# Rebased semaphore counts, with initial increments and shifted waits, in the dense, attention, indexer and FFN stages

A Trainium2 kernel in raw Bass, reviewed for correctness before it was run.

## The reference

~~~python
import jax, jax.numpy as jnp
from jax import lax
import numpy as np
D_MODEL = 1024
BATCH = 1
SEQ = 1024
DEPTH = 2
HEAD_DIM = 64
N_HEADS = D_MODEL // HEAD_DIM
N_HEADS_A = N_HEADS // 2
N_HEADS_B = N_HEADS - N_HEADS_A
N_HEADS_C = N_HEADS
IDX_HEADS = 16
IDX_DIM = 64
TOPK_MAX = 256
DIL_PATTERNS = ((128, 1), (512, 4), (2048, 16))
Q_BLOCK = 128
D_FF = 2816
CONV_WIDTH = 3
P_DIM = 256
ROPE_THETA = 10000.0
EPS = 1e-6
N_EVEN = (DEPTH + 1) // 2
N_ODD = DEPTH // 2
EVEN_SPLITS = (N_HEADS_A * HEAD_DIM,) * 3 + (N_HEADS_A,) + (N_HEADS_B * HEAD_DIM,) * 3 + (IDX_HEADS * IDX_DIM, IDX_DIM, IDX_HEADS)
WIN_EVEN = int(sum(EVEN_SPLITS))
WIN_ODD = 3 * N_HEADS_C * HEAD_DIM
kernel_name = "fox_dsa_dilated_hybrid_trunk"
def rmsnorm(x, g):
    xf = x.astype(jnp.float32)
    y = xf * lax.rsqrt(jnp.mean(xf * xf, axis=-1, keepdims=True) + EPS)
    return (y * g.astype(jnp.float32)).astype(x.dtype)
def rope(x, pos):
    half = x.shape[-1] // 2
    inv_freq = ROPE_THETA ** (-jnp.arange(half, dtype=jnp.float32) / half)
    ang = pos.astype(jnp.float32)[:, None] * inv_freq[None, :]
    cos = jnp.cos(ang)[None, :, None, :]
    sin = jnp.sin(ang)[None, :, None, :]
    xf = x.astype(jnp.float32)
    x1, x2 = xf[..., :half], xf[..., half:]
    return jnp.concatenate([x1 * cos - x2 * sin, x2 * cos + x1 * sin], axis=-1).astype(x.dtype)
def fox_attention(q, k, v, log_f):
    B, S, H, D = q.shape
    scale = D ** -0.5
    c = jnp.cumsum(log_f, axis=1).transpose(0, 2, 1)
    kpos = jnp.arange(S)
    def block(i):
        t0 = i * Q_BLOCK
        qb = lax.dynamic_slice_in_dim(q, t0, Q_BLOCK, axis=1)
        cb = lax.dynamic_slice_in_dim(c, t0, Q_BLOCK, axis=2)
        s = jnp.einsum('bqhd,bkhd->bhqk', qb, k, preferred_element_type=jnp.float32) * scale
        s = s + cb[..., :, None] - c[..., None, :]
        qpos = t0 + jnp.arange(Q_BLOCK)
        causal = kpos[None, :] <= qpos[:, None]
        prob = jax.nn.softmax(jnp.where(causal[None, None], s, -jnp.inf), axis=-1)
        return jnp.einsum('bhqk,bkhd->bqhd', prob.astype(v.dtype), v)
    out = lax.map(block, jnp.arange(S // Q_BLOCK))
    return out.transpose(1, 0, 2, 3, 4).reshape(B, S, H, D)
def dsa_attention(q, k, v, q_idx, k_idx, w_idx, topk):
    B, S, H, D = q.shape
    scale = D ** -0.5
    kpos = jnp.arange(S)
    gather = jax.vmap(lambda arr, idx: arr[idx])
    def block(i):
        t0 = i * Q_BLOCK
        qpos = t0 + jnp.arange(Q_BLOCK)
        qi = lax.dynamic_slice_in_dim(q_idx, t0, Q_BLOCK, axis=1)
        wi = lax.dynamic_slice_in_dim(w_idx, t0, Q_BLOCK, axis=1).astype(jnp.float32)
        qb = lax.dynamic_slice_in_dim(q, t0, Q_BLOCK, axis=1)
        logits = jnp.einsum('bqhd,bkd->bqhk', qi, k_idx, preferred_element_type=jnp.float32)
        score = jnp.einsum('bqh,bqhk->bqk', wi, jax.nn.relu(logits))
        visible = kpos[None, :] <= qpos[:, None]
        score = jnp.where(visible[None], score, -jnp.inf)
        _, sel = lax.top_k(score, topk)
        valid = sel <= qpos[None, :, None]
        ks = gather(k, sel)
        vs = gather(v, sel)
        s = jnp.einsum('bqhd,bqkhd->bhqk', qb, ks, preferred_element_type=jnp.float32) * scale
        s = jnp.where(valid[:, None], s, -jnp.inf)
        prob = jax.nn.softmax(s, axis=-1)
        return jnp.einsum('bhqk,bqkhd->bqhd', prob.astype(v.dtype), vs)
    out = lax.map(block, jnp.arange(S // Q_BLOCK))
    return out.transpose(1, 0, 2, 3, 4).reshape(B, S, H, D)
def dilated_window(q, k, v, window, dil):
    B, S, H, D = q.shape
    span = window // dil
    unit = dil * Q_BLOCK
    s_pad = -(-S // unit) * unit
    n_chunk = s_pad // unit
    scale = D ** -0.5
    def to_sub(x):
        x = jnp.pad(x, ((0, 0), (0, s_pad - S), (0, 0), (0, 0)))
        x = x.reshape(B, s_pad // dil, dil, H, D).transpose(0, 2, 1, 3, 4)
        return x.reshape(B, dil, n_chunk, Q_BLOCK, H, D)
    def with_prev(x):
        prev = jnp.pad(x, ((0, 0), (0, 0), (1, 0), (0, 0), (0, 0), (0, 0)))[:, :, :-1]
        return jnp.concatenate([prev, x], axis=3)
    qs = to_sub(q)
    kk = with_prev(to_sub(k))
    vv = with_prev(to_sub(v))
    s = jnp.einsum('brcqhd,brckhd->brchqk', qs, kk, preferred_element_type=jnp.float32) * scale
    qi = jnp.arange(Q_BLOCK)[:, None]
    kj = jnp.arange(2 * Q_BLOCK)[None, :]
    dist = qi + Q_BLOCK - kj
    band = (dist >= 0) & (dist <= span)
    before_start = (jnp.arange(n_chunk) == 0)[:, None, None] & (kj < Q_BLOCK)[None]
    mask = band[None] & ~before_start
    s = jnp.where(mask[None, None, :, None], s, -jnp.inf)
    m = jnp.max(s, axis=-1, keepdims=True)
    e = jnp.exp(s - m)
    den = jnp.sum(e, axis=-1)
    o = jnp.einsum('brchqk,brckhd->brcqhd', e, vv.astype(jnp.float32)) / den.transpose(0, 1, 2, 4, 3)[..., None]
    lse = (m[..., 0] + jnp.log(den)).transpose(0, 1, 2, 4, 3)
    o = o.reshape(B, dil, s_pad // dil, H, D).transpose(0, 2, 1, 3, 4).reshape(B, s_pad, H, D)[:, :S]
    lse = lse.reshape(B, dil, s_pad // dil, H).transpose(0, 2, 1, 3).reshape(B, s_pad, H)[:, :S]
    return o, lse
def dilated_attention(q, k, v):
    outs, lses = [], []
    for window, dil in DIL_PATTERNS:
        o, lse = dilated_window(q, k, v, window, dil)
        outs.append(o)
        lses.append(lse)
    alpha = jax.nn.softmax(jnp.stack(lses, axis=0), axis=0)
    return jnp.einsum('pbsh,pbshd->bshd', alpha, jnp.stack(outs, axis=0)).astype(q.dtype)
def even_mixer(h, w_in, b_f, qn_a, kn_a, qn_b, kn_b, w_out):
    B, S, _ = h.shape
    pos = jnp.arange(S)
    topk = min(TOPK_MAX, S // 4)
    proj = h @ w_in
    cuts = [int(c) for c in np.cumsum(EVEN_SPLITS)[:-1]]
    qa, ka, va, fa, qb, kb, vb, qi, ki, wi = jnp.split(proj, cuts, axis=-1)
    heads = lambda t, n: t.reshape(B, S, n, HEAD_DIM)
    qa = rmsnorm(heads(qa, N_HEADS_A), qn_a)
    ka = rmsnorm(heads(ka, N_HEADS_A), kn_a)
    log_f = jax.nn.log_sigmoid(fa.astype(jnp.float32) + b_f.astype(jnp.float32))
    out_a = fox_attention(qa, ka, heads(va, N_HEADS_A), log_f)
    qb = rope(rmsnorm(heads(qb, N_HEADS_B), qn_b), pos)
    kb = rope(rmsnorm(heads(kb, N_HEADS_B), kn_b), pos)
    qi = rope(qi.reshape(B, S, IDX_HEADS, IDX_DIM), pos) * (IDX_DIM ** -0.5)
    ki = rope(ki[:, :, None, :], pos)[:, :, 0, :]
    wi = wi * (IDX_HEADS ** -0.5)
    out_b = dsa_attention(qb, kb, heads(vb, N_HEADS_B), qi, ki, wi, topk)
    merged = jnp.concatenate([out_a.reshape(B, S, -1), out_b.reshape(B, S, -1)], axis=-1)
    return merged @ w_out
def odd_mixer(h, w_in, qn_c, kn_c, w_out):
    B, S, _ = h.shape
    pos = jnp.arange(S)
    q, k, v = jnp.split(h @ w_in, 3, axis=-1)
    q = rope(rmsnorm(q.reshape(B, S, N_HEADS_C, HEAD_DIM), qn_c), pos)
    k = rope(rmsnorm(k.reshape(B, S, N_HEADS_C, HEAD_DIM), kn_c), pos)
    v = v.reshape(B, S, N_HEADS_C, HEAD_DIM)
    return dilated_attention(q, k, v).reshape(B, S, -1) @ w_out
def causal_dwconv(x, w, b):
    c = x.shape[-1]
    y = lax.conv_general_dilated(x, w[:, None, :].astype(x.dtype), window_strides=(1,),
                                 padding=[(CONV_WIDTH - 1, 0)],
                                 dimension_numbers=('NWC', 'WIO', 'NWC'),
                                 feature_group_count=c)
    return y + b
def conv_ffn(h, w_gate, w_up, conv_w, conv_b, w_down):
    g = causal_dwconv(h @ w_gate, conv_w, conv_b)
    return (jax.nn.gelu(g) * (h @ w_up)) @ w_down
def setup_inputs(seed: int = 0) -> dict:
    key = jax.random.key(seed)
    ks = jax.random.split(key, 24)
    f32 = jnp.float32
    nrm = lambda k, shape, sc: jax.random.normal(k, shape, f32) * sc
    gain = lambda k, shape: 1.0 + 0.05 * jax.random.normal(k, shape, f32)
    return {
        "x": nrm(ks[0], (BATCH, SEQ, D_MODEL), 1.0),
        "p": nrm(ks[1], (DEPTH, BATCH, SEQ, P_DIM), 1.0),
        "norm_mix": gain(ks[2], (DEPTH, D_MODEL)),
        "w_in_even": nrm(ks[3], (N_EVEN, D_MODEL, WIN_EVEN), D_MODEL ** -0.5),
        "b_forget": 3.0 + 0.5 * jax.random.normal(ks[4], (N_EVEN, N_HEADS_A), f32),
        "q_norm_a": gain(ks[5], (N_EVEN, HEAD_DIM)),
        "k_norm_a": gain(ks[6], (N_EVEN, HEAD_DIM)),
        "q_norm_b": gain(ks[7], (N_EVEN, HEAD_DIM)),
        "k_norm_b": gain(ks[8], (N_EVEN, HEAD_DIM)),
        "w_in_odd": nrm(ks[9], (N_ODD, D_MODEL, WIN_ODD), D_MODEL ** -0.5),
        "q_norm_c": gain(ks[10], (N_ODD, HEAD_DIM)),
        "k_norm_c": gain(ks[11], (N_ODD, HEAD_DIM)),
        "w_out": nrm(ks[12], (DEPTH, D_MODEL, D_MODEL), 0.5 * D_MODEL ** -0.5),
        "norm_ffn": gain(ks[13], (DEPTH, D_MODEL)),
        "w_gate": nrm(ks[14], (DEPTH, D_MODEL, D_FF), D_MODEL ** -0.5),
        "w_up": nrm(ks[15], (DEPTH, D_MODEL, D_FF), D_MODEL ** -0.5),
        "conv_w": nrm(ks[16], (DEPTH, CONV_WIDTH, D_FF), CONV_WIDTH ** -0.5),
        "conv_b": nrm(ks[17], (DEPTH, D_FF), 0.02),
        "w_down": nrm(ks[18], (DEPTH, D_FF, D_MODEL), 0.5 * D_FF ** -0.5),
        "norm_ple": gain(ks[19], (DEPTH, D_MODEL)),
        "w_ple_gate": nrm(ks[20], (DEPTH, D_MODEL, D_MODEL), D_MODEL ** -0.5),
        "w_ple_proj": nrm(ks[21], (DEPTH, P_DIM, D_MODEL), 0.5 * P_DIM ** -0.5),
    }
def reference(x, p, norm_mix, w_in_even, b_forget, q_norm_a, k_norm_a, q_norm_b, k_norm_b,
              w_in_odd, q_norm_c, k_norm_c, w_out, norm_ffn, w_gate, w_up, conv_w, conv_b,
              w_down, norm_ple, w_ple_gate, w_ple_proj):
    for i in range(DEPTH):
        h = rmsnorm(x, norm_mix[i])
        j = i // 2
        if i % 2 == 0:
            x = x + even_mixer(h, w_in_even[j], b_forget[j], q_norm_a[j], k_norm_a[j],
                               q_norm_b[j], k_norm_b[j], w_out[i])
        else:
            x = x + odd_mixer(h, w_in_odd[j], q_norm_c[j], k_norm_c[j], w_out[i])
        h = rmsnorm(x, norm_ffn[i])
        x = x + conv_ffn(h, w_gate[i], w_up[i], conv_w[i], conv_b[i], w_down[i])
        gate = jax.nn.sigmoid(rmsnorm(x, norm_ple[i]) @ w_ple_gate[i])
        x = x + gate * (p[i] @ w_ple_proj[i])
    return x
_drawn_inputs = setup_inputs
def setup_inputs(seed=0):
    import zlib
    import numpy as np
    out = dict(_drawn_inputs(seed))
    spreads = {}
    factors = {'norm_mix': 4.154,
     'q_norm_a': 8.0,
     'k_norm_a': 8.0,
     'q_norm_b': 8.0,
     'k_norm_b': 8.0,
     'q_norm_c': 8.0,
     'k_norm_c': 8.0,
     'conv_b': 6.852,
     'norm_ple': 8.0}
    for name, (base, spread) in spreads.items():
        noise = np.random.default_rng([zlib.crc32(name.encode()), seed]).standard_normal(out[name].shape)
        drawn = base * np.exp(spread * noise) if base else spread * noise
        out[name] = __import__('jax').numpy.asarray(drawn.astype(out[name].dtype))
    for name, factor in factors.items():
        out[name] = (out[name] * factor).astype(out[name].dtype)
    return out
~~~

## The kernel before

This version passed the check below.

Parts that the change does not touch are left out, as marked.

~~~python
from contextlib import ExitStack
import numpy as np
import concourse.bass as bass
from concourse import mybir
ALU = mybir.AluOpType
ACT = mybir.ActivationFunctionType
AX_X = mybir.AxisListType.X
F32 = mybir.dt.float32
F32R = mybir.dt.float32r
I32 = mybir.dt.int32
P = 128
D = 1024
SEQ = 1024
NT = SEQ // P
KD = D // P
HD = 64
FF = 2816
NFB = FF // P
PD = 256
IDXH = 16
TOPK = 256
TSEL = TOPK // P
EPS = 1e-6
NEG = -1e30
DIL = ((128, 1), (512, 4), (2048, 16))
SCALE = HD ** -0.5
QA, KA, VA, QB, KB_, VB, QI = (512 * n for n in range(7))
TAIL = 4096
F_AT, KI_AT, WI_AT = TAIL, TAIL + 8, TAIL + 72
TAILW = 88
EVEN_SRC = [0, 512, 1024, 1544, 2056, 2568, 3080, 3592]
# ... lines 32 to 52 left out
class Stage:
# ... lines 54 to 61 left out
    def sb(self, name, shape, dt=F32):
        return self.ctx.enter_context(self.nc.sbuf_tensor(f"{self.name}_{name}", shape, dt))
    def ps(self, name, shape, dt=F32):
        return self.ctx.enter_context(self.nc.psum_tensor(f"{self.name}_{name}", shape, dt))
    def sem(self, name):
        self.used.append(self.nc.alloc_semaphore(f"{self.name}_{name}"))
# ... lines 68 to 74 left out
def transpose_stage(nc, name, src, hi, lo, ident, kb, gain=None):
# ... lines 76 to 79 left out
    with Stage(nc, name) as st:
# ... lines 81 to 90 left out
        def bank(t, h):
            return nbank * (t % 2) + h
        if gain is not None:
            @block.sync
            def _(sp):
# ... lines 96 to 104 left out
        def _(act):
            if gain is not None:
                for t in range(NT):
                    if t:
# ... lines 109 to 116 left out
        def _(dve):
            def make(t):
                if t >= 2:
                    dve.wait_ge(turned, nbank * (t - 1))
                if gain is None:
                    dve.tensor_copy(xn[:, t % 2, :], src[:, t, :]).then_inc(xn_ready, 1)
                else:
                    dve.scalar_tensor_tensor(xn[:, t % 2, :], src[:, t, :], rstd[:, t:t + 1], g[:],
                                             ALU.mult, ALU.mult).then_inc(xn_ready, 1)
            if gain is not None:
                dve.wait_ge(squares, NT)
                dve.tensor_scalar(ss[:], ss[:], 1.0 / width, EPS, ALU.mult, ALU.add).then_inc(mean, 1)
# ... lines 129 to 150 left out
def dense_stage(nc, name, hi, lo, pieces, strip_w, chunks=2, store=None, resid=None, stats=None,
                loop=0, tails=0):
    S = len(pieces)
    kc = KD // chunks
    widths = [strip_w] * (S - 1) + [tails or strip_w]
    NB = 4
    stat_strips = stats.shape[2] * HD // strip_w if stats is not None else 0
    with Stage(nc, name) as st:
        raw = st.sb("raw", [P, 2, kc, strip_w])
        w_hi = st.sb("w_hi", [P, 2, KD, strip_w], F32R)
        w_lo = st.sb("w_lo", [P, 2, KD, strip_w], F32R)
        out = st.sb("out", [P, 2, strip_w]) if store is not None else None
        sq = st.sb("sq", [P, strip_w]) if stats is not None else None
        acc = st.ps("acc", [P, NB, 512])
        raw_in = [st.sem(f"raw_in{b}") for b in range(2)]
        hi_ready, lo_ready, strip_done, filled, bank_free = (st.sem(n) for n in ("hi_ready", "lo_ready", "strip_done", "filled", "bank_free"))
        copied, squared, summed = (st.sem(n) for n in ("copied", "squared", "summed"))
        stored = [st.sem(f"stored{b}") for b in range(2)]
        block = st.block()
        def strips(engine, body):
# ... lines 171 to 174 left out
            for s in range(2 * loop, S):
                body(s, s % 2, widths[s], widths[s + 1] if s + 1 < S else None)
        @block.sync
        def _(sp):
            def load(s, c):
                n = chunks * s + c
                if n >= 2:
                    sp.wait_ge(lo_ready, n - 1)
                for col, w in pieces[s]:
                    sp.dma_start(raw[:, n % 2, :, col:col + w.shape[1]],
                                 w[c * kc * P:(c + 1) * kc * P, :].rearrange("(k p) n -> p k n", p=P)).then_inc(raw_in[n % 2], 16)
            for c in range(chunks):
                load(0, c)
            for s in range(S):
                if s + 1 < S:
                    for c in range(chunks):
                        load(s + 1, c)
                if store is not None:
                    for t in range(NT):
                        u = NT * s + t
                        sp.wait_ge(copied, u + 1)
                        sp.dma_start(store[t * P:(t + 1) * P, s * strip_w:s * strip_w + widths[s]],
                                     out[:, t % 2, 0:widths[s]]).then_inc(stored[t % 2], 16)
            if store is not None:
                for b in range(2):
                    sp.wait_ge(stored[b], 16 * (NT // 2) * S)
        landed = {}
        for s in range(S):
            for c in range(chunks):
                n = chunks * s + c
                landed[n] = landed.get(n - 2, 0) + 16 * len(pieces[s])
        def arrival(s, c):
            if isinstance(s, int):
                return landed[chunks * s + c]
            return 16 * (s * (chunks // 2) + c // 2 + 1)
        @block.scalar
        def _(act):
            def split(s, b, w):
                for c in range(chunks):
                    act.wait_ge(raw_in[c % 2], arrival(s, c))
                    if not isinstance(s, int) or s >= 2:
                        act.wait_ge(strip_done, s - 1)
                    act.activation(w_hi[:, b, c * kc:(c + 1) * kc, 0:w], raw[:, c % 2, :, 0:w], ACT.Copy).then_inc(hi_ready, 1)
            def body(s, b, w, w_next):
                if w_next:
                    split(s + 1, 1 - b, w_next)
                if store is not None:
                    for t in range(NT):
                        act.wait_ge(filled, NT * s + t + 1)
                        if not isinstance(s, int) or NT * s + t >= 2:
                            act.wait_ge(stored[t % 2], (s * (NT // 2) + t // 2) * 16)
                        if stats is not None:
                            seen = NT * s + t if not isinstance(s, int) else min(NT * s + t, NT * stat_strips + 1)
                            act.wait_ge(squared, seen)
                        act.activation(out[:, t % 2, 0:w], acc[:, t % NB, 0:w], ACT.Copy).then_inc(copied, 1)
                        act.wait_ge(copied, NT * s + t + 1)
                        act.sem_inc(bank_free, 1)
            split(0, 0, widths[0])
            strips(act, body)
        @block.vector
        def _(dve):
            def split(s, b, w):
# ... lines 237 to 240 left out
            def body(s, b, w, w_next):
                if w_next:
                    split(s + 1, 1 - b, w_next)
                for t in range(NT):
                    if resid is not None:
                        dve.wait_ge(filled, NT * s + t + 1)
                        cols = resid[:, t, bass.ds(s * strip_w, w)]
                        dve.tensor_tensor(cols, acc[:, t % NB, 0:w], cols, ALU.add).then_inc(bank_free, 1)
                    if stats is not None and (not isinstance(s, int) or s < stat_strips):
                        u = NT * s + t
                        dve.wait_ge(copied, u + 1)
                        dve.wait_ge(summed, u)
                        dve.tensor_tensor(sq[:, 0:w], out[:, t % 2, 0:w], out[:, t % 2, 0:w], ALU.mult).then_inc(squared, 1)
                        dve.wait_ge(squared, u + 2)
                        g = w // HD
                        dve.tensor_reduce(stats[:, t, bass.ds(s * (strip_w // HD), g)],
                                          sq[:, 0:g * HD].rearrange("p (g d) -> p g d", d=HD), AX_X, ALU.add).then_inc(summed, 1)
            if stats is not None:
                dve.sem_inc(squared, 1)
            split(0, 0, widths[0])
            strips(dve, body)
        @block.tensor
        def _(pe):
            def body(s, b, w, w_next):
                for t in range(NT):
                    pe.wait_ge(bank_free, NT * s + t + 1)
                    for k in range(KD):
                        if t == 0 and k % kc == 0:
                            pe.wait_ge(lo_ready, chunks * s + k // kc + 1)
                        mm = mm3(pe, acc[:, t % NB, 0:w], hi[:, k, t * P:(t + 1) * P], lo[:, k, t * P:(t + 1) * P],
                                 w_hi[:, b, k, 0:w], w_lo[:, b, k, 0:w], k == 0, k == KD - 1)
                    mm.then_inc(filled, 1)
                pe.wait_ge(filled, NT * (s + 1))
                pe.sem_inc(strip_done, 1)
            pe.sem_inc(bank_free, NB)
            strips(pe, body)
def rstd_stage(nc, name, stats):
    n = stats.shape[1] * stats.shape[2]
    flat = stats[:, :, :].rearrange("p t g -> p (t g)")
    with Stage(nc, name) as st:
        half = st.sb("half", [P, n])
        step = st.sem("step")
        block = st.block()
        @block.gpsimd
        def _(pool):
# ... lines 286 to 290 left out
def attention_stage(nc, name, proj, q_at, k_at, v_at, nh, rope, q_gain, k_gain, rstd, q_grp, k_grp,
                    masks, decay, merged, m_at, ident):
    AUG = 4 if decay is not None else 0
    with Stage(nc, name) as st:
# ... lines 295 to 306 left out
        kl = st.sb("kl", [P, 2, SEQ], F32R)
        qaug = st.sb("qaug", [P, 2, SEQ], F32R) if AUG else None
        kaug = st.sb("kaug", [P, 2, SEQ], F32R) if AUG else None
        p = st.sb("p", [P, 2, SEQ])
        pt = st.sb("pt", [P, 2, NT, P])
# ... lines 312 to 321 left out
        (pool_step, raw_free, stage_ready, stage_free, turned, hi_done, lo_done) = (
            st.sem(n) for n in ("pool_step", "raw_free", "stage_ready", "stage_free", "turned", "hi_done", "lo_done"))
        (s_done, max_done, exp_done, ta_done, tb_done, ea_done, eb_done, pv_done, rden_ready, norm_done) = (
            st.sem(n) for n in ("s_done", "max_done", "exp_done", "ta_done", "tb_done", "ea_done", "eb_done",
                                "pv_done", "rden", "norm_done"))
        seen, turn_seen = st.sem("seen"), st.sem("turn_seen")
        block = st.block()
        LOOP = nh // 2 - 1
# ... lines 330 to 336 left out
        def _(sp):
            sp.dma_start(v[:], proj[:, v_at:v_at + nh * HD].rearrange("(t p) c -> p t c", p=P)).then_inc(v_in, 16)
            for i, g in enumerate((q_gain, k_gain)):
                sp.dma_start(gains[:, i, :], g.partition_broadcast(P)).then_inc(tab_in, 16)
            if rope is not None:
                for i in range(2):
                    sp.dma_start(cs[:, i, :, :], rope[i].rearrange("(t p) c -> p t c", p=P)).then_inc(tab_in, 16)
# ... lines 344 to 363 left out
        def _(pool):
            steps = [0]
            def link(ins):
                ins.then_inc(pool_step, 1)
                steps[0] += 1
            n_tab = 2 + (2 if rope is not None else 0)
            pool.wait_ge(tab_in, 16 * n_tab)
            if rope is not None:
                half = HD // 2
                for i in range(2):
# ... lines 374 to 378 left out
            base = steps[0]
            per_head = 6 if rope is not None else 6
            def body(h, b, more):
                at = [0]
# ... lines 383 to 391 left out
                settle()
                pool.sem_inc(raw_free, 1)
                pool.wait_ge(stage_free, 4 * h + 4)
                if rope is None:
                    for i in range(2):
                        go(pool.tensor_tensor(stage[:, b, i, :, 0:HD], xn[:, i, :, :],
                                              gains[:, i:i + 1, :].to_broadcast([P, NT, HD]), ALU.mult))
                        rows = decay[:, :, bass.ds(h * 2 + i, 1), :].rearrange("p t o c -> p t (o c)")
                        go(pool.tensor_copy(stage[:, b, i, :, HD:HD + AUG], rows))
                else:
                    half = HD // 2
                    flat = lambda x: x[:, :, :, :].rearrange("p i t d -> p (i t) d")
# ... lines 404 to 408 left out
                settle()
                pool.sem_inc(stage_ready, 1)
            with pool.Fori(0, nh // 2) as j:
                for b in range(2):
# ... lines 413 to 416 left out
        def _(act):
# ... lines 418 to 428 left out
            def body(h, b, more):
                for t in range(NT):
                    u = h * NT + t
                    n = min(t + 1, 4)
                    act.wait_ge(ta_done, u + 1)
                    act.activation(pt[:, t % 2, 0:n, :], ps_pt[:, 0, 0:n * P].rearrange("p (k q) -> p k q", q=P),
                                   ACT.Copy).then_inc(ea_done, 1)
                    if t < 4 and more:
                        hi_part(h + 1, 1 - b, t)
                    if t + 2 < NT or more:
                        if t >= 4:
                            act.wait_ge(tb_done, h * 4 + (t - 3))
                        act.wait_ge(norm_done, u)
                        exps(u + 2, (t + 2) % NT, b)
            for n in range(4):
                hi_part(0, 0, n)
            for t in range(2):
                exps(t, t, 0)
            heads(act, body)
        @block.vector
        def _(dve):
            def lo_part(h, b, n):
                i, half = n // 2, n % 2
                cols = slice(half * 512, half * 512 + 512)
                dve.wait_ge(hi_done, 4 * h + n + 1)
                if i == 0:
                    dve.tensor_tensor(q2[HD:P, b, cols], ps_t[0:HD, :], q2[0:HD, b, cols].bitcast(F32), ALU.subtract).then_inc(lo_done, 1)
                else:
                    dve.tensor_tensor(kl[0:HD, b, cols], ps_t[0:HD, :], kh[0:HD, b, cols].bitcast(F32), ALU.subtract).then_inc(lo_done, 1)
            def row_max(u, t):
                dve.wait_ge(s_done, u + 1)
                dve.sem_inc(seen, 1)
                s = ps_s[:, t % 2, 0:(t + 1) * P]
                dve.tensor_tensor_reduce(s, s, masks[t], -SCALE, 1e38, ALU.add, ALU.min,
                                         nmax[:, t % 2:t % 2 + 1]).then_inc(max_done, 1)
            def body(h, b, more):
                for t in range(NT):
                    u = h * NT + t
                    if t >= 4:
                        dve.wait_ge(tb_done, h * 4 + (t - 3))
                        dve.tensor_copy(pt[:, t % 2, 4:t + 1, :], ps_pt[:, 1, 0:(t - 3) * P].rearrange("p (k q) -> p k q", q=P)).then_inc(eb_done, 1)
                    if t < 4 and more:
                        lo_part(h + 1, 1 - b, t)
                    if t + 2 < NT or more:
                        row_max(u + 2, (t + 2) % NT)
                    dve.wait_ge(pv_done, u + 1)
                    dve.reciprocal(rden[:, t % 2:t % 2 + 1], den[:, t % 4:t % 4 + 1]).then_inc(rden_ready, 1)
                    dve.wait_ge(rden_ready, u + 1)
                    dve.tensor_scalar(merged[:, t, bass.ds(h * HD + m_at, HD)], ps_o[:, 0:HD], rden[:, t % 2:t % 2 + 1],
                                      None, ALU.mult).then_inc(norm_done, 1)
            for n in range(4):
                lo_part(0, 0, n)
            for t in range(2):
                row_max(t, t)
            heads(dve, body)
        @block.tensor
        def _(pe):
            def turn(h, b, n):
                i, half = n // 2, n % 2
                if n == 0:
                    pe.wait_ge(stage_ready, h + 1)
                if not isinstance(h, int) or 4 * h + n >= 1:
                    pe.wait_ge(lo_done, 4 * h + n)
                pe.sem_inc(turn_seen, 1)
                for k in range(4):
                    mm = pe.transpose(ps_t[0:HD + AUG, k * P:(k + 1) * P], stage[:, b, i, half * 4 + k, :], ident)
                mm.then_inc(turned, 1)
                pe.wait_ge(turned, 4 * h + n + 1)
                pe.sem_inc(stage_free, 1)
            def logits(h, t, b):
                for at in range(0, (t + 1) * P, 512):
                    end = min(at + 512, (t + 1) * P)
                    s = ps_s[:, t % 2, at:end]
                    q = q2[:, b, t * P:(t + 1) * P]
                    if AUG:
                        pe.matmul(s, qaug[HD:HD + AUG, b, t * P:(t + 1) * P], kaug[HD:HD + AUG, b, at:end], start=True, stop=False)
                    pe.matmul(s, q, kl[:, b, at:end], start=not AUG, stop=False)
                    mm = pe.matmul(s, q, kh[:, b, at:end], start=False, stop=True)
                mm.then_inc(s_done, 1)
            def head_ready(h, b):
                pe.wait_ge(dup_in[b], (h - b) * 16 + 32)
            def body(h, b, more):
                for t in range(NT):
                    u = h * NT + t
                    pe.wait_ge(exp_done, u + 1)
                    if not isinstance(h, int) or u >= 1:
                        pe.wait_ge(ea_done, u)
                    for k in range(min(t + 1, 4)):
                        mm = pe.transpose(ps_pt[:, 0, k * P:(k + 1) * P], p[:, t % 2, k * P:(k + 1) * P], ident)
                    mm.then_inc(ta_done, 1)
                    if t >= 4:
                        pe.wait_ge(eb_done, h * 4 + (t - 4))
                        for k in range(4, t + 1):
                            mm = pe.transpose(ps_pt[:, 1, (k - 4) * P:(k - 3) * P], p[:, t % 2, k * P:(k + 1) * P], ident)
                        mm.then_inc(tb_done, 1)
                    if t < 4 and more:
                        turn(h + 1, 1 - b, t)
                    if t + 2 < NT:
                        logits(h, t + 2, b)
                    elif more:
                        if t + 2 == NT:
                            head_ready(h + 1, 1 - b)
                        logits(h + 1, t + 2 - NT, 1 - b)
                    pe.wait_ge(ea_done, u + 1)
                    if t >= 4:
                        pe.wait_ge(eb_done, h * 4 + (t - 3))
                    if not isinstance(h, int) or u >= 1:
                        pe.wait_ge(norm_done, u)
                    for k in range(t + 1):
                        mm = pe.matmul(ps_o[:, 0:HD], pt[:, t % 2, k, :], v[:, k, bass.ds(h * HD, HD)],
                                       start=(k == 0), stop=(k == t))
                    mm.then_inc(pv_done, 1)
            pe.sem_inc(stage_free, 8)
            for n in range(4):
                turn(0, 0, n)
            head_ready(0, 0)
            logits(0, 0, 0)
# ... lines 546 to 548 left out
def decay_stage(nc, name, proj, b_forget, square, decay, nh):
    with Stage(nc, name) as st:
# ... lines 551 to 566 left out
        def _(dve):
# ... lines 568 to 574 left out
            dve.wait_ge(astep, 3)
            link(dve.scalar_tensor_tensor(lf[:], f[:], 0.0, a[:], ALU.min, ALU.subtract))
            dve.wait_ge(sums, 1)
            link(dve.tensor_scalar(c[:], ps[:], 1.0 / SCALE, None, ALU.mult))
# ... lines 579 to 603 left out
SELW = sel_at(NT)
NSEL = NT - TSEL
def indexer_stage(nc, name, proj, rope, score, ident):
    T0 = TSEL
    QW = NSEL * P
    with Stage(nc, name) as st:
# ... lines 610 to 623 left out
        raw_in = [st.sem(f"raw_in{b}") for b in range(2)]
        (dup_in, pool_step, raw_free, stage_ready, stage_free, turned, hi_done, lo_done, s_done, relu_done, acc_done, zeroed, s_free) = (
            st.sem(n) for n in ("dup_in", "pool_step", "raw_free", "stage_ready", "stage_free", "turned", "hi_done",
                                "lo_done", "s_done", "relu_done", "acc_done", "zeroed", "s_free"))
        seen = st.sem("seen")
        block = st.block()
        LOOP = IDXH // 2 - 1
        SC = HD ** -0.5 * IDXH ** -0.5
# ... lines 632 to 657 left out
        def _(pool):
# ... lines 659 to 668 left out
            rotate(stage[:, 1, :, :], ki[:], 0, NT, lambda k: pool.wait_ge(pool_step, k))
            pool.sem_inc(stage_ready, 1)
            with pool.Fori(0, IDXH // 2) as j:
                for b in range(2):
# ... lines 673 to 675 left out
                    rotate(stage[:, b, 0:NSEL, :], raw[:, b, :, :], T0, NSEL,
                           lambda k: pool.wait_ge(pool_step, h * 4 + (4 + k)))
                    pool.sem_inc(raw_free, 1)
                    pool.sem_inc(stage_ready, 1)
        halves = [(0, 4), (4, NSEL)]
        @block.scalar
        def _(act):
            def hi_part(h, b, n):
                lo_t, hi_t = halves[n]
                act.wait_ge(turned, h * 2 + (3 + n))
                act.activation(q2[0:HD, b, lo_t * P:hi_t * P], ps_t[0:HD, n, 0:(hi_t - lo_t) * P], ACT.Copy).then_inc(hi_done, 1)
            def body(h, b, more):
                for t in range(T0, NT):
                    u = h * NSEL + (t - T0)
                    act.wait_ge(s_done, u + 1)
                    act.wait_ge(acc_done, u)
                    act.activation(r[:, t % 2, 0:(t + 1) * P], ps_s[:, t % 2, 0:(t + 1) * P], ACT.Relu).then_inc(relu_done, 1)
                    if t - T0 < 2 and more:
                        hi_part(h + 1, 1 - b, t - T0)
            for n in range(2):
                act.wait_ge(turned, n + 1)
                act.activation(kh[0:HD, n * 512:(n + 1) * 512], ps_t[0:HD, n, :], ACT.Copy).then_inc(hi_done, 1)
            for n in range(2):
                hi_part(0, 0, n)
            heads(act, body)
        @block.vector
        def _(dve):
# ... lines 703 to 707 left out
            def body(h, b, more):
                for t in range(T0, NT):
                    u = h * NSEL + (t - T0)
                    cols = score[:, sel_at(t):sel_at(t + 1)]
                    dve.wait_ge(relu_done, u + 1)
                    dve.sem_inc(s_free, 1)
                    dve.scalar_tensor_tensor(cols, r[:, t % 2, 0:(t + 1) * P], wi[:, t, bass.ds(h, 1)], cols,
                                             ALU.mult, ALU.add).then_inc(acc_done, 1)
                    if t - T0 < 2 and more:
                        lo_part(h + 1, 1 - b, t - T0)
            dve.sem_inc(acc_done, 1)
            dve.wait_ge(tab_in, 64)
            for n in range(2):
                dve.wait_ge(hi_done, n + 1)
                dve.tensor_tensor(kl[0:HD, n * 512:(n + 1) * 512], ps_t[0:HD, n, :],
                                  kh[0:HD, n * 512:(n + 1) * 512].bitcast(F32), ALU.subtract).then_inc(lo_done, 1)
            dve.tensor_scalar(wi[:], wi[:], SC, None, ALU.mult).then_inc(zeroed, 1)
            dve.wait_ge(zeroed, 2)
            for n in range(2):
                lo_part(0, 0, n)
            heads(dve, body)
        @block.tensor
        def _(pe):
            def turn(h, b, n):
# ... lines 732 to 734 left out
                pe.wait_ge(lo_done, h * 2 + (1 + n))
                pe.sem_inc(seen, 1)
                for k in range(lo_t, hi_t):
                    mm = pe.transpose(ps_t[0:HD, n, (k - lo_t) * P:(k - lo_t + 1) * P], stage[:, b, k, :], ident)
                mm.then_inc(turned, 1)
                if n == 1:
                    pe.wait_ge(turned, h * 2 + 4)
                    pe.sem_inc(stage_free, 1)
            def body(h, b, more):
                pe.wait_ge(lo_done, h * 2 + 4)
                for t in range(T0, NT):
                    u = h * NSEL + (t - T0)
                    pe.wait_ge(s_free, u + 1)
                    for at in range(0, (t + 1) * P, 512):
                        end = min(at + 512, (t + 1) * P)
                        q = q2[:, b, (t - T0) * P:(t - T0 + 1) * P]
                        pe.matmul(ps_s[:, t % 2, at:end], q, kl[:, at:end], start=True, stop=False)
                        mm = pe.matmul(ps_s[:, t % 2, at:end], q, kh[:, at:end], start=False, stop=True)
                    mm.then_inc(s_done, 1)
                    if t - T0 < 2 and more:
                        turn(h + 1, 1 - b, t - T0)
            pe.sem_inc(s_free, 2)
            pe.wait_ge(stage_ready, 1)
            for n in range(2):
# ... lines 759 to 761 left out
            pe.wait_ge(turned, 2)
            pe.sem_inc(stage_free, 2)
            for n in range(2):
                turn(0, 0, n)
            pe.wait_ge(dup_in, 32)
            heads(pe, body)
def select_stage(nc, name, score, bits, seen, causal, y):
    with Stage(nc, name) as st:
        thr = st.sb("thr", [P, NSEL], I32)
# ... lines 771 to 783 left out
        def _(dve):
# ... lines 785 to 800 left out
            link(dve.tensor_scalar(sign[:], tmp[:], 2.0, -1.0, ALU.mult, ALU.add))
            link(dve.tensor_scalar(want[:], seen, -1.0, float(2 * TOPK - 1), ALU.mult, ALU.add))
            link(dve.tensor_tensor(want[:], want[:], tmp[:], ALU.mult))
            link(dve.scalar_tensor_tensor(want[:], seen, float(TOPK - 1), want[:], ALU.subtract, ALU.add))
            for t, cols, i in tiles:
                diag = slice(cols.stop - P, cols.stop)
# ... lines 807 to 835 left out
def ffn_stage(nc, name, hi, lo, w_gate, w_up, w_down, conv_w, conv_b, x, ident):
    NG = NFB // 2
    with Stage(nc, name) as st:
# ... lines 839 to 852 left out
        w_hi_done, w_lo_done = st.sem("w_hi_done"), st.sem("w_lo_done")
        (gu_done, g_in, base_done, conv1, conv_done, gelu_done, prod_done, hi_done, lo_done, unit_free, down_done,
         added, group_done) = (st.sem(n) for n in ("gu_done", "g_in", "base_done", "conv1", "conv_done", "gelu_done", "prod_done",
                                       "hi_done", "lo_done", "unit_free", "down_done", "added", "group_done"))
        block = st.block()
        @block.sync
# ... lines 859 to 879 left out
        def _(act):
# ... lines 881 to 885 left out
                for b in range(2):
                    act.wait_ge(raw_in[2][b], grp * 16 + 16)
                    act.activation(w_hi[2][:, b, :], raw[2][:, b, :], ACT.Copy).then_inc(w_hi_done, 1)
            def unit(grp, b, half):
                u = 4 * grp + (2 * b + half)
                cols = slice(half * 512, half * 512 + 512)
                blk = 2 * grp + b
                act.wait_ge(gu_done, u + 1)
                if half == 0:
                    act.wait_ge(conv_done, 4 * grp + 2 * b)
                act.activation(g[:, 2 + half * 512:514 + half * 512], ps_gu[:, half, 0, :], ACT.Copy).then_inc(g_in, 1)
                act.activation(c[:, half, :], ps_gu[:, half, 0, :], ACT.Identity, bias=cw[:, 3, bass.ds(blk, 1)],
                               scale=cw[:, 2, bass.ds(blk, 1)]).then_inc(base_done, 1)
                act.wait_ge(conv_done, u + 1)
                act.activation(act_f[:, half, :], c[:, half, :], ACT.Gelu_apprx_tanh).then_inc(gelu_done, 1)
                act.wait_ge(prod_done, u + 1)
                act.sem_inc(unit_free, 1)
                act.wait_ge(group_done, grp)
                act.activation(a_hi[:, b, cols], act_f[:, half, :], ACT.Copy).then_inc(hi_done, 1)
            def body(grp, last):
                for b in range(2):
                    for half in range(2):
                        unit(grp, b, half)
                    if not last:
                        act.wait_ge(gu_done, grp * 4 + (2 * b + 2))
                        split_gu(grp + 1, b)
                if not last:
                    act.wait_ge(group_done, grp + 1)
                    split_down(grp + 1)
            for b in range(2):
                split_gu(0, b)
            split_down(0)
            act.wait_ge(ready, 2)
            with act.Fori(0, NG - 1) as i:
                body(i, False)
            body(NG - 1, True)
        @block.vector
        def _(dve):
            def low(grp, k):
                n, b = (k % 2, k // 2) if k < 4 else (2, k - 4)
                dve.wait_ge(w_hi_done, grp * 6 + (k + 1))
                dve.tensor_tensor(w_lo[n][:, b, :], raw[n][:, b, :], w_hi[n][:, b, :].bitcast(F32), ALU.subtract).then_inc(w_lo_done, 1)
            def unit(grp, b, half):
# ... lines 929 to 936 left out
                dve.scalar_tensor_tensor(c[:, half, :], g[:, at - 2:at + 510], cw[:, 0, bass.ds(blk, 1)], c[:, half, :],
                                         ALU.mult, ALU.add).then_inc(conv_done, 1)
                dve.wait_ge(gelu_done, u + 1)
                dve.tensor_tensor(act_f[:, half, :], act_f[:, half, :], ps_gu[:, half, 1, :], ALU.mult).then_inc(prod_done, 1)
                dve.wait_ge(hi_done, u + 1)
                dve.tensor_tensor(a_lo[:, b, cols], act_f[:, half, :], a_hi[:, b, cols].bitcast(F32), ALU.subtract).then_inc(lo_done, 1)
            def body(grp, last):
                for b in range(2):
                    for half in range(2):
                        unit(grp, b, half)
                    if not last:
                        for n in range(2):
                            low(grp + 1, 2 * b + n)
                for t in range(NT):
                    for n in range(2):
                        dve.wait_ge(down_done, grp * 16 + (2 * t + n + 1))
                        cols = x[:, t, n * 512:(n + 1) * 512]
                        dve.tensor_tensor(cols, ps_d[:, (2 * t + n) % 4, :], cols, ALU.add).then_inc(added, 1)
                if not last:
                    for b in range(2):
                        low(grp + 1, 4 + b)
            dve.memset(g[:, 0:2], 0.0).then_inc(ready, 1)
            dve.wait_ge(cw_t, 1)
            dve.tensor_copy(cw[:].rearrange("p a b -> p (a b)"), ps_d[:, 0, 0:4 * NFB]).then_inc(ready, 1)
            for k in range(6):
                low(0, k)
            dve.wait_ge(ready, 2)
            with dve.Fori(0, NG - 1) as i:
                body(i, False)
            body(NG - 1, True)
        @block.tensor
        def _(pe):
            def body(grp):
# ... lines 970 to 992 left out
                                     w_hi[2][:, b, n * 512:(n + 1) * 512], w_lo[2][:, b, n * 512:(n + 1) * 512], b == 0, b == 1)
                        mm.then_inc(down_done, 1)
                pe.wait_ge(down_done, grp * 16 + 16)
                pe.sem_inc(group_done, 1)
            pe.wait_ge(cw_in, 32)
            pe.transpose(ps_d[:, 0, 0:4 * NFB], cw4[:], ident[0:4 * NFB, 0:4 * NFB]).then_inc(cw_t, 1)
            pe.wait_ge(ready, 2)
            pe.sem_inc(unit_free, 2)
            pe.sem_inc(added, 4)
            with pe.Fori(0, NG) as i:
                body(i)
def ple_stage(nc, name, hi, lo, p_hi, p_lo, w_gate, w_proj, x):
    KP = PD // P
    KA_ = KD + KP
    CH = KA_ // 2
    with Stage(nc, name) as st:
        raw = st.sb("raw", [P, 2, 2, 512])
        w_hi = st.sb("w_hi", [P, 2, KA_, 512], F32R)
        w_lo = st.sb("w_lo", [P, 2, KA_, 512], F32R)
# ... lines 1012 to 1019 left out
        def _(sp):
            for s in range(2):
                for c in range(CH):
                    n = CH * s + c
                    if n >= 2:
                        sp.wait_ge(lo_ready, n - 1)
                    w, at = (w_gate, 2 * c) if c < KD // 2 else (w_proj, 2 * c - KD)
                    sp.dma_start(raw[:, n % 2, :, :], w[at * P:(at + 2) * P, s * 512:(s + 1) * 512]
                                 .rearrange("(k p) n -> p k n", p=P)).then_inc(raw_in[n % 2], 16)
# ... lines 1029 to 1081 left out
def trunk(nc, a, out, until=None):
    tiles = lambda ap: ap.rearrange("(t p) c -> p t c", p=P)
    proj = nc.dram_tensor("proj", (SEQ, TAIL + TAILW), F32, kind="Internal").ap()
    Stage.used.clear()
    with Stage(nc, "k") as top:
# ... lines 1087 to 1090 left out
        for layer in range(2):
            L = f"l{layer}"
            even = layer == 0
            with Stage(nc, L + "mix") as mix:
                groups = 64 if even else 32
                stats = mix.sb("stats", [P, NT, groups])
                with Stage(nc, L + "h") as hs:
# ... lines 1098 to 1100 left out
                    if even:
                        w = a["w_in_even"][0]
                        pieces = [[(0, w[:, c:c + 512])] for c in EVEN_SRC] + [[(0, w[:, 1536:1544]), (8, w[:, 4104:4184])]]
                        dense_stage(nc, L + "in", hi, lo, pieces, 512, store=proj, stats=stats, loop=3, tails=TAILW)
                    else:
                        w = a["w_in_odd"][0]
                        pieces = [[(0, w[:, c:c + 512])] for c in range(0, 3072, 512)]
                        dense_stage(nc, L + "in", hi, lo, pieces, 512, store=proj, stats=stats, loop=2)
                if until == L + "in":
                    break
# ... lines 1111 to 1175 left out
NAMES = ["x", "p", "norm_mix", "w_in_even", "b_forget", "q_norm_a", "k_norm_a", "q_norm_b", "k_norm_b",
         "w_in_odd", "q_norm_c", "k_norm_c", "w_out", "norm_ffn", "w_gate", "w_up", "conv_w", "conv_b",
         "w_down", "norm_ple", "w_ple_gate", "w_ple_proj"]
def kernel(**inputs):
# ... lines 1180 to 1184 left out
    aps = {n[3:]: nc.dram_tensor(n, v.shape, mybir.dt.from_np(v.dtype), kind="ExternalInput").ap() for n, v in arrays.items()}
    out = nc.dram_tensor("out", (1, SEQ, D), F32, kind="ExternalOutput").ap()
# ... lines 1187 to 1190 left out
~~~

## The change

The change gives several progress semaphores a starting credit, so that waits computed from loop registers start from a positive count on the first trip instead of zero. `stored`, `strip_done`, `squared`, `summed`, `ea_done`, `eb_done`, `norm_done`, `acc_done`, `conv_done` and `group_done` are each incremented once by their producing engine before its main work. Every wait on them is meant to be raised by the same amount. The schedule, the buffers and the arithmetic of the kernel are meant to stay as they were.

~~~diff
--- before.py
+++ after.py
@@ -182,8 +182,11 @@
                     sp.wait_ge(lo_ready, n - 1)
                 for col, w in pieces[s]:
                     sp.dma_start(raw[:, n % 2, :, col:col + w.shape[1]],
                                  w[c * kc * P:(c + 1) * kc * P, :].rearrange("(k p) n -> p k n", p=P)).then_inc(raw_in[n % 2], 16)
+            if store is not None:
+                for b in range(2):
+                    sp.sem_inc(stored[b], 16)
             for c in range(chunks):
                 load(0, c)
             for s in range(S):
                 if s + 1 < S:
@@ -196,9 +199,9 @@
                         sp.dma_start(store[t * P:(t + 1) * P, s * strip_w:s * strip_w + widths[s]],
                                      out[:, t % 2, 0:widths[s]]).then_inc(stored[t % 2], 16)
             if store is not None:
                 for b in range(2):
-                    sp.wait_ge(stored[b], 16 * (NT // 2) * S)
+                    sp.wait_ge(stored[b], 16 * (NT // 2) * S + 16)
         landed = {}
         for s in range(S):
             for c in range(chunks):
                 n = chunks * s + c
@@ -212,20 +215,20 @@
             def split(s, b, w):
                 for c in range(chunks):
                     act.wait_ge(raw_in[c % 2], arrival(s, c))
                     if not isinstance(s, int) or s >= 2:
-                        act.wait_ge(strip_done, s - 1)
+                        act.wait_ge(strip_done, s)
                     act.activation(w_hi[:, b, c * kc:(c + 1) * kc, 0:w], raw[:, c % 2, :, 0:w], ACT.Copy).then_inc(hi_ready, 1)
             def body(s, b, w, w_next):
                 if w_next:
                     split(s + 1, 1 - b, w_next)
                 if store is not None:
                     for t in range(NT):
                         act.wait_ge(filled, NT * s + t + 1)
                         if not isinstance(s, int) or NT * s + t >= 2:
-                            act.wait_ge(stored[t % 2], (s * (NT // 2) + t // 2) * 16)
+                            act.wait_ge(stored[t % 2], (s * (NT // 2) + (t // 2 + 1)) * 16)
                         if stats is not None:
-                            seen = NT * s + t if not isinstance(s, int) else min(NT * s + t, NT * stat_strips + 1)
+                            seen = NT * s + (t + 1) if not isinstance(s, int) else min(NT * s + t, NT * stat_strips) + 1
                             act.wait_ge(squared, seen)
                         act.activation(out[:, t % 2, 0:w], acc[:, t % NB, 0:w], ACT.Copy).then_inc(copied, 1)
                         act.wait_ge(copied, NT * s + t + 1)
                         act.sem_inc(bank_free, 1)
@@ -248,16 +251,17 @@
                         dve.tensor_tensor(cols, acc[:, t % NB, 0:w], cols, ALU.add).then_inc(bank_free, 1)
                     if stats is not None and (not isinstance(s, int) or s < stat_strips):
                         u = NT * s + t
                         dve.wait_ge(copied, u + 1)
-                        dve.wait_ge(summed, u)
+                        dve.wait_ge(summed, u + 1)
                         dve.tensor_tensor(sq[:, 0:w], out[:, t % 2, 0:w], out[:, t % 2, 0:w], ALU.mult).then_inc(squared, 1)
-                        dve.wait_ge(squared, u + 2)
+                        dve.wait_ge(squared, u + 3)
                         g = w // HD
                         dve.tensor_reduce(stats[:, t, bass.ds(s * (strip_w // HD), g)],
                                           sq[:, 0:g * HD].rearrange("p (g d) -> p g d", d=HD), AX_X, ALU.add).then_inc(summed, 1)
             if stats is not None:
-                dve.sem_inc(squared, 1)
+                dve.sem_inc(squared, 2)
+                dve.sem_inc(summed, 1)
             split(0, 0, widths[0])
             strips(dve, body)
         @block.tensor
         def _(pe):
@@ -272,8 +276,9 @@
                     mm.then_inc(filled, 1)
                 pe.wait_ge(filled, NT * (s + 1))
                 pe.sem_inc(strip_done, 1)
             pe.sem_inc(bank_free, NB)
+            pe.sem_inc(strip_done, 1)
             strips(pe, body)
 def rstd_stage(nc, name, stats):
     n = stats.shape[1] * stats.shape[2]
     flat = stats[:, :, :].rearrange("p t g -> p (t g)")
@@ -437,10 +442,11 @@
                         hi_part(h + 1, 1 - b, t)
                     if t + 2 < NT or more:
                         if t >= 4:
                             act.wait_ge(tb_done, h * 4 + (t - 3))
-                        act.wait_ge(norm_done, u)
+                        act.wait_ge(norm_done, u + 1)
                         exps(u + 2, (t + 2) % NT, b)
+            act.sem_inc(ea_done, 1)
             for n in range(4):
                 hi_part(0, 0, n)
             for t in range(2):
                 exps(t, t, 0)
@@ -475,8 +481,10 @@
                     dve.reciprocal(rden[:, t % 2:t % 2 + 1], den[:, t % 4:t % 4 + 1]).then_inc(rden_ready, 1)
                     dve.wait_ge(rden_ready, u + 1)
                     dve.tensor_scalar(merged[:, t, bass.ds(h * HD + m_at, HD)], ps_o[:, 0:HD], rden[:, t % 2:t % 2 + 1],
                                       None, ALU.mult).then_inc(norm_done, 1)
+            dve.sem_inc(eb_done, 1)
+            dve.sem_inc(norm_done, 1)
             for n in range(4):
                 lo_part(0, 0, n)
             for t in range(2):
                 row_max(t, t)
@@ -511,14 +519,14 @@
                 for t in range(NT):
                     u = h * NT + t
                     pe.wait_ge(exp_done, u + 1)
                     if not isinstance(h, int) or u >= 1:
-                        pe.wait_ge(ea_done, u)
+                        pe.wait_ge(ea_done, u + 1)
                     for k in range(min(t + 1, 4)):
                         mm = pe.transpose(ps_pt[:, 0, k * P:(k + 1) * P], p[:, t % 2, k * P:(k + 1) * P], ident)
                     mm.then_inc(ta_done, 1)
                     if t >= 4:
-                        pe.wait_ge(eb_done, h * 4 + (t - 4))
+                        pe.wait_ge(eb_done, h * 4 + (t - 3))
                         for k in range(4, t + 1):
                             mm = pe.transpose(ps_pt[:, 1, (k - 4) * P:(k - 3) * P], p[:, t % 2, k * P:(k + 1) * P], ident)
                         mm.then_inc(tb_done, 1)
                     if t < 4 and more:
@@ -528,13 +536,13 @@
                     elif more:
                         if t + 2 == NT:
                             head_ready(h + 1, 1 - b)
                         logits(h + 1, t + 2 - NT, 1 - b)
-                    pe.wait_ge(ea_done, u + 1)
+                    pe.wait_ge(ea_done, u + 2)
                     if t >= 4:
-                        pe.wait_ge(eb_done, h * 4 + (t - 3))
+                        pe.wait_ge(eb_done, h * 4 + (t - 2))
                     if not isinstance(h, int) or u >= 1:
-                        pe.wait_ge(norm_done, u)
+                        pe.wait_ge(norm_done, u + 1)
                     for k in range(t + 1):
                         mm = pe.matmul(ps_o[:, 0:HD], pt[:, t % 2, k, :], v[:, k, bass.ds(h * HD, HD)],
                                        start=(k == 0), stop=(k == t))
                     mm.then_inc(pv_done, 1)
@@ -687,9 +695,9 @@
             def body(h, b, more):
                 for t in range(T0, NT):
                     u = h * NSEL + (t - T0)
                     act.wait_ge(s_done, u + 1)
-                    act.wait_ge(acc_done, u)
+                    act.wait_ge(acc_done, u + 1)
                     act.activation(r[:, t % 2, 0:(t + 1) * P], ps_s[:, t % 2, 0:(t + 1) * P], ACT.Relu).then_inc(relu_done, 1)
                     if t - T0 < 2 and more:
                         hi_part(h + 1, 1 - b, t - T0)
             for n in range(2):
@@ -714,9 +722,9 @@
                     dve.scalar_tensor_tensor(cols, r[:, t % 2, 0:(t + 1) * P], wi[:, t, bass.ds(h, 1)], cols,
                                              ALU.mult, ALU.add).then_inc(acc_done, 1)
                     if t - T0 < 2 and more:
                         lo_part(h + 1, 1 - b, t - T0)
-            dve.sem_inc(acc_done, 1)
+            dve.sem_inc(acc_done, 2)
             dve.wait_ge(tab_in, 64)
             for n in range(2):
                 dve.wait_ge(hi_done, n + 1)
                 dve.tensor_tensor(kl[0:HD, n * 512:(n + 1) * 512], ps_t[0:HD, n, :],
@@ -891,17 +899,17 @@
                 cols = slice(half * 512, half * 512 + 512)
                 blk = 2 * grp + b
                 act.wait_ge(gu_done, u + 1)
                 if half == 0:
-                    act.wait_ge(conv_done, 4 * grp + 2 * b)
+                    act.wait_ge(conv_done, 4 * grp + (2 * b + 1))
                 act.activation(g[:, 2 + half * 512:514 + half * 512], ps_gu[:, half, 0, :], ACT.Copy).then_inc(g_in, 1)
                 act.activation(c[:, half, :], ps_gu[:, half, 0, :], ACT.Identity, bias=cw[:, 3, bass.ds(blk, 1)],
                                scale=cw[:, 2, bass.ds(blk, 1)]).then_inc(base_done, 1)
-                act.wait_ge(conv_done, u + 1)
+                act.wait_ge(conv_done, u + 2)
                 act.activation(act_f[:, half, :], c[:, half, :], ACT.Gelu_apprx_tanh).then_inc(gelu_done, 1)
                 act.wait_ge(prod_done, u + 1)
                 act.sem_inc(unit_free, 1)
-                act.wait_ge(group_done, grp)
+                act.wait_ge(group_done, grp + 1)
                 act.activation(a_hi[:, b, cols], act_f[:, half, :], ACT.Copy).then_inc(hi_done, 1)
             def body(grp, last):
                 for b in range(2):
                     for half in range(2):
@@ -909,9 +917,9 @@
                     if not last:
                         act.wait_ge(gu_done, grp * 4 + (2 * b + 2))
                         split_gu(grp + 1, b)
                 if not last:
-                    act.wait_ge(group_done, grp + 1)
+                    act.wait_ge(group_done, grp + 2)
                     split_down(grp + 1)
             for b in range(2):
                 split_gu(0, b)
             split_down(0)
@@ -954,8 +962,9 @@
                         dve.tensor_tensor(cols, ps_d[:, (2 * t + n) % 4, :], cols, ALU.add).then_inc(added, 1)
                 if not last:
                     for b in range(2):
                         low(grp + 1, 4 + b)
+            dve.sem_inc(conv_done, 1)
             dve.memset(g[:, 0:2], 0.0).then_inc(ready, 1)
             dve.wait_ge(cw_t, 1)
             dve.tensor_copy(cw[:].rearrange("p a b -> p (a b)"), ps_d[:, 0, 0:4 * NFB]).then_inc(ready, 1)
             for k in range(6):
@@ -998,8 +1007,9 @@
             pe.transpose(ps_d[:, 0, 0:4 * NFB], cw4[:], ident[0:4 * NFB, 0:4 * NFB]).then_inc(cw_t, 1)
             pe.wait_ge(ready, 2)
             pe.sem_inc(unit_free, 2)
             pe.sem_inc(added, 4)
+            pe.sem_inc(group_done, 1)
             with pe.Fori(0, NG) as i:
                 body(i)
 def ple_stage(nc, name, hi, lo, p_hi, p_lo, w_gate, w_proj, x):
     KP = PD // P
~~~

## The check

The check is the build for the chip, then a run in the instruction-level simulator with its race detector on. The run must end, and the outputs must be finite and agree with the reference within bounds. The ways it can end:

A. it passes
B. a data race: two accesses to the same memory (SBUF, PSUM or DRAM) that nothing orders, a PSUM bank conflict among them
C. a semaphore race: a wait that different increments can meet, or an increment or clear that is not ordered with a wait and can change what the wait sees
D. deadlock or hang: instructions wait on each other for ever, whether the build finds the cycle, the simulator stops, or the run times out
E. NaN or inf turns up in an output or on the way
F. wrong values: finite, but they differ from the reference by more than the check allows
G. a read of memory that was never written or still holds another tile's data, or an access out of bounds
H. the build refuses the kernel: no space, an operand or instruction that the hardware rules do not allow, or a check of the builder such as low-precision accumulation
I. the chip stops the program with an error

## The review, before the run

**Least trusted: `squared` in `dense_stage`, in the strips past the statistics.**
- ACT writes `out[:, t % 2, 0:w]`. DVE reads it for the square, and the store DMA reads it too.
- Before writing tile u, ACT must know that the square of tile u-2 is done, so u-1 squares must be complete.
- The credit is now 2 (`dve.sem_inc(squared, 2)`), so the threshold must be u+1.
- The register path has `NT * s + (t + 1)`, which is right.
- Once the statistics end, the threshold must saturate at all squares, `NT * stat_strips + 2`.
- The old line, `min(NT * s + t, NT * stat_strips + 1)` with credit 1, saturated correctly. The new `min(NT * s + t, NT * stat_strips) + 1` saturates at `NT * stat_strips + 1`, one square short.

Numbers for layer 0:
- `groups` is 64, so `stat_strips` = 64·64/512 = 8. S = 9 and `loop=3`, so strips 6 to 8 are static.
- u = 64 waits for 65 = 2 + 63 squares. It overwrites slot 0, last squared at u = 62, which is safe.
- u = 65 overwrites slot 1, last squared at u = 63. It needs 2 + 64 = 66 but waits for 65 again, which covers squares 0 to 62 only.

Other paths that might order DVE's square 63 before ACT's copy 65:
- `stored[1]` >= (32+1)·16 covers the store DMA of u = 63, not the DVE read.
- `filled` >= 66 comes from PE. PE waits on `bank_free`, which ACT increments here, and on `lo_ready` for strip 8.
- DVE produces that `lo_ready` in `split(s + 1, ...)` at the head of body(7), before squares 56 to 63.
- `copied` runs from ACT to DVE, the wrong direction.
- In strip 8 DVE does nothing, since `s < stat_strips` is false.

Nothing orders the two accesses. The tail copy writes columns 0:88, which lie inside the 0:512 that the square reads. Layer 1 repeats the fault at u = 33 (`stat_strips` 4, S 6). In time the square probably finishes well before two more tiles of matmuls, so values would likely be right, but a detector that credits only the awaited increments reports it.

**`stored`.** Credit 16 from SP precedes every DMA on it. ACT needs (s·4 + t//2 + 1)·16, and the final wait is 64·S + 16. Only one store per slot is in flight, so partial increments cannot mix. The Trainium skill's DMA page advises that a DMA semaphore be 0 at its first DMA use. This breaks that advice and leaves a small risk of a refusal.

**`strip_done`.** Strip s needs s-1 strips finished plus credit 1, which is s. The first trip, `split(s + 1)` at s = 0, waits for 1. Safe.

**`summed` and DVE's own `squared` wait.** 1 + u and 2 + u + 1 match `u + 1` and `u + 3`. Safe.

**Attention.**
- `ea_done` has credit 1. The waits u+1 and u+2 mean u and u+1 evacuations.
- `eb_done` has credit 1. t-3 and t-2 replace t-4 and t-3.
- `norm_done` has credit 1, and both ACT and PE wait for u+1.

The meaning is unchanged, and each credit is issued before its engine's first blocking wait, so no new cycle appears.

**Indexer.** `acc_done` has credit 2 and the wait is u+1, so u-1 accumulations are done. `r` has two slots and NSEL is 6, so parity holds across heads.

**FFN.** `conv_done` has credit 1 and the waits are 4·grp+2b+1 and u+2. `group_done` has credit 1 and the waits are grp+1 and grp+2. PE gives its credit before the loop, after `ready`, which does not depend on ACT's units. Safe.

**Single incrementer.** Apart from `stored`, each rebased semaphore is incremented by one engine in program order in the code shown, with its credit first, so two increments cannot compete for a threshold.

**Shapes, dtypes, numerics, memory.** Untouched.

Chances: A 12%, B 77%, C 4%, D 2%, E 0.5%, F 1.5%, G 0.5%, H 2%, I 0.5%.

Forecast: B.

## The result

The version failed with a data race.

~~~text
RaceCondition: Single-core race (core 0)
WRITE(l0in_out) without proper synchronization with prior op READ(l0in_out) which is DVE instruction #170, but this WRITE is only synchronized with DVE instructions through #168.
Prior Instruction I-1171 : DVE TensorTensor wait:S[l0in_summed]>=64 out=[dt.float32@l0in_sq_set:[[512, 128], [1, 512]]] in=[dt.float32@l0in_out_set+512:[[1024, 128], [1, 512]], dt.float32@l0in_out_set+512:[[1024, 128], [1, 512]]] op=AluOpType.mult  update:S[l0in_squared]++1
Current Instruction I-790 : ACT Activation wait:S[l0in_squared]>=65 out=[dt.float32@l0in_out_set+512:[[1024, 128], [1, 88]]] in=[dt.float32@l0in_acc_set+512:[[2048, 128], [1, 88]], 0, 1, 0] func=ActivationFunctionType.Copy  update:S[l0in_copied]++1
~~~

## The repair

A later version passed the same check. Against the failing version:

~~~diff
--- before.py
+++ after.py
@@ -221,19 +221,19 @@
             def body(s, b, w, w_next):
                 if w_next:
                     split(s + 1, 1 - b, w_next)
                 if store is not None:
                     for t in range(NT):
                         act.wait_ge(filled, NT * s + t + 1)
                         if not isinstance(s, int) or NT * s + t >= 2:
                             act.wait_ge(stored[t % 2], (s * (NT // 2) + (t // 2 + 1)) * 16)
                         if stats is not None:
-                            seen = NT * s + (t + 1) if not isinstance(s, int) else min(NT * s + t, NT * stat_strips) + 1
+                            seen = NT * s + (t + 1) if not isinstance(s, int) else min(NT * s + t + 1, NT * stat_strips + 2)
                             act.wait_ge(squared, seen)
                         act.activation(out[:, t % 2, 0:w], acc[:, t % NB, 0:w], ACT.Copy).then_inc(copied, 1)
                         act.wait_ge(copied, NT * s + t + 1)
                         act.sem_inc(bank_free, 1)
             split(0, 0, widths[0])
             strips(act, body)
         @block.vector
         def _(dve):
             def split(s, b, w):
~~~

## Why

**The fault.** ACT and DVE share `out`, which has two slots picked by `t % 2`. ACT copies a finished tile into a slot, and DVE reads that slot for the square. Before ACT refills a slot for tile u, square u-2 must be done, so u-1 squares must be complete. The wait on `squared` carries this order.

The change raised the credit on `squared` from 1 to 2 (`dve.sem_inc(squared, 2)`). The right threshold became u+1, with a ceiling of `NT * stat_strips + 2` once no more squares follow. The static form was instead written as `min(NT * s + t, NT * stat_strips) + 1`. Its ceiling is `NT * stat_strips + 1`, one below the final value of the semaphore.

The line before the change, `min(NT * s + t, NT * stat_strips + 1)`, had its ceiling at credit 1 plus all squares. The rewrite moved the `+ 1` outside the `min`. That raised the first argument by one and left the ceiling where it was, although the credit had grown.

**The arithmetic in layer 0.**
- `groups` is 64, so `stat_strips` is 8, and `pieces` has 9 strips. The loop covers strips 0 to 5, and strips 6 to 8 are unrolled.
- Tile 64 (strip 8, t = 0) waits for 65, which is 2 + 63, so squares 0 to 62 are done. It refills slot 0, last squared as tile 62. This is safe.
- Tile 65 (strip 8, t = 1) waits for min(65, 64) + 1 = 65 as well. It refills slot 1, last squared as tile 63, and needs 66.

The message matches. The write is an ACT Copy with `wait:S[l0in_squared]>=65`, 88 columns wide (the tail strip), at offset 512 (slot 1). The prior read is the square with `wait:S[l0in_summed]>=64`. That wait is `u + 1`, so it is tile 63. In code order, square 62, reduce 62 and square 63 follow each other, which fits "through #168" against #170.

**No other path orders the two.**
- `stored[1]` covers the store DMA of tile 63, not the DVE read.
- `filled` comes from PE, which waits on DVE directly only through `lo_ready`; its waits on `bank_free` lead back to ACT, whose earlier waits on `squared` reach square 62 at most. The `lo_ready` increments for strip 8 come from `split(s + 1, ...)` at the head of body(7), before squares 56 to 63.
- `copied` runs from ACT to DVE.

**The repair.** Its one changed line is `min(NT * s + t + 1, NT * stat_strips + 2)`. Tile 65 now waits for min(66, 66) = 66, the credit plus all 64 squares. Tiles 66 to 71 also wait for 66. The semaphore does reach 66, and square 63 waits for `copied` at 64, not for the copy of tile 65, so the higher threshold closes no cycle. The missing order is restored, so this is a cure and does not merely silence the check.

The other rebased semaphores (`stored`, `strip_done`, `summed`, and those of the attention, indexer and FFN stages) stay as they were in the failing version. The repaired version passed with them, so they have nothing to do with this failure.

**Not settled.** The same formula is one short in layer 1: `stat_strips` is 4, S is 6, and tile 33 would wait for 33 where 34 is needed. The failing run reports only the race in layer 0, so that second race was not run to a report. Nothing shows whether the values would have been wrong, or how the tool numbers instructions.

## On a chip

On a chip the order would be missing too: if DVE lagged, square 63 would read columns that ACT had already overwritten with tile 65, and the sums of squares of tile 63 that cover those columns would be wrong. This rests on the code and on the Trainium skill's "Trainium Architecture — The Big Picture", which says engines synchronize only through semaphores and calls unsynchronized access to the same memory a real hazard. How often DVE would lag that far is shown nowhere; ACT's copy of tile 64 and the store DMA of tile 63 stand in between, while the matmuls of tiles 64 and 65 may already be done, since `acc` has four banks.

## The review in hindsight

The review named the cause and chose the right letter. The deciding step was "The new `min(NT * s + t, NT * stat_strips) + 1` saturates at `NT * stat_strips + 1`, one square short." It put the ceiling of the wait beside the final value of the semaphore (credit 2 plus 64 squares) instead of checking only the unsaturated argument, which is right.

It then tested both tiles at the boundary. Tile 64 came out safe, and tile 65 came out waiting for 65 where 66 was needed. It also closed the alternative orders through `stored`, `filled`, `lo_ready` and `copied` one by one. The tool message shows exactly this pair, down to the threshold 65 and the 88 columns.

The doubt raised about the credit on `stored` had no consequence in this check: the repaired version keeps `sp.sem_inc(stored[b], 16)` and passed. No chip was run, and the rule in the Trainium skill's "DMA: Bandwidth & Descriptors" that a DMA semaphore must be 0 at its first DMA use still stands there.

## What to carry to other kernels

When a semaphore gets a larger starting credit, the threshold of every wait on it must move by the same amount, each argument of a `min` included, the ceiling too. Compute the final value of the semaphore and compare it with the saturated threshold, then test the first two tiles past the point where the producer stops. With double-buffered slots, a ceiling one short can be harmless on the first such tile and a race on the second.
